# A change to a kernel

A Trainium2 kernel in Tile for eight cores. Each change is traced through the code before it is run; then its result is given, and at the end why.

## The inputs

From the reference program:

~~~python
D_MODEL = 1024
BATCH = 1
SEQ = 1024
DEPTH = 1
D_MIX = D_MODEL
D_A = D_MIX // 2
D_B = D_MIX - D_A
CHUNK = 128
H_A = 4
HD_A = D_A // H_A
H_B = 4
HD_B = D_B // H_B
CONV_W = 31
D_FF = 4 * D_MODEL
IN_COLS = 2 * D_A + 2 * D_B
EPS = 1e-6
DEPTH_2 = 2
N_A_LAYERS = DEPTH_2 // 2
N_B_LAYERS = DEPTH_2 - N_A_LAYERS
QB = 128
DA_HEAD_DIM = 64
DA_HEADS = D_MODEL // (2 * DA_HEAD_DIM)
DA_QK = DA_HEADS * 2 * DA_HEAD_DIM
DA_V = DA_HEADS * 2 * DA_HEAD_DIM
DA_IN = 2 * DA_QK + DA_V + DA_V
LAMBDA_INIT = tuple(0.8 - 0.6 * math.exp(-0.3 * l) for l in range(N_A_LAYERS))
SB_HEAD_DIM = 64
SB_HEADS = D_MODEL // SB_HEAD_DIM
SB_W = SB_HEADS * SB_HEAD_DIM
SB_IN = SB_W + SB_W
ROPE_THETA = 500000.0
ROT_DIM = DA_HEAD_DIM // 4
RMS_EPS = 1e-6
_drawn_inputs = setup_float32
def setup_float32(seed=0):
    out = dict(first_inputs(seed))
    for name, value in second_inputs(seed + 1).items():
        if name != "x":
            out[name + "_2"] = value
    return out
def setup_float32(seed=0):
    import zlib
    import numpy as np
    out = dict(_drawn_inputs(seed))
    spreads = {}
    factors = {'sgu_ln_g': 3.856,
     'sgu_ln_b': 8.0,
     'conv_ln_b': 4.939,
     'a_norm_2': 4.021,
     'a_q_norm_2': 8.0,
     'a_k_norm_2': 8.0,
     'a_lq1_2': 7.542,
     'a_lk1_2': 5.4,
     'a_lk2_2': 4.772,
     'a_subln_2': 6.245,
     'kv_norm_2': 7.005,
     'b_norm_2': 7.102}
    for name, (base, spread) in spreads.items():
        noise = np.random.default_rng([zlib.crc32(name.encode()), seed]).standard_normal(out[name].shape)
        drawn = base * np.exp(spread * noise) if base else spread * noise
        out[name] = __import__('jax').numpy.asarray(drawn.astype(out[name].dtype))
    for name, factor in factors.items():
        out[name] = (out[name] * factor).astype(out[name].dtype)
    return out
def setup_inputs():
    return {k: jnp.asarray(v).astype(jnp.bfloat16) for k, v in setup_float32(0).items()}
~~~

## The kernel

This version passes the check below. Parts that the changes do not touch are left out, as marked.

~~~python
import math
import numpy as np
import concourse.bass as bass
import concourse.tile as tile
from concourse import mybir
from concourse.kernels.custom_comms.mesh import (
    tile_mesh_allgather_device,
    tile_mesh_alltoall_device,
)
F32 = mybir.dt.float32
BF = mybir.dt.bfloat16
FH = mybir.dt.float16
ACT = mybir.ActivationFunctionType
ALU = mybir.AluOpType
AX = mybir.AxisListType
P = 128
EPS = 1e-6
LAMBDA_INIT = 0.8 - 0.6 * math.exp(0.0)
# ... lines 19 to 22 left out
def kernel(tc: tile.TileContext, ins: dict, outs: list) -> None:
# ... lines 24 to 31 left out
    cs_t = nc.inline_tensor(np.ascontiguousarray(cs))
# ... lines 33 to 37 left out
    masks_np = np.concatenate(
# ... lines 39 to 45 left out
        axis=1,
# ... lines 47 to 49 left out
    with ExitStack() as ctx:
        const = ctx.enter_context(tc.sbuf_pool(name="const", bufs=1))
        wp = ctx.enter_context(tc.sbuf_pool(name="wp", bufs=10))
# ... lines 53 to 61 left out
        eye = const.tile([P, P], F32, name="eye")
# ... lines 63 to 65 left out
        def bcast(name, src, n):
            t = const.tile([P, n], BF, name=name)
            nc.sync.dma_start(out=t[:], in_=src.partition_broadcast(P))
            return t
        def wcols(src, c0, n=512, eng=None):
            t = wp.tile([P, 8, n], BF, name="w")
            (eng or nc.sync).dma_start(
                out=t[:], in_=src[:, c0 : c0 + n].rearrange("(k p) c -> p k c", p=P)
            )
            return t
        g1 = bcast("g1", ins["norm1_g"][0], 1024)
        w_in = ins["w_in"][0]
        w_gate = wcols(w_in, 1536)
        w_val = wcols(w_in, 1024)
        rowc = const.tile([1, 1024], BF, name="rowc")
        nc.sync.dma_start(out=rowc[:, 0:512], in_=ins["conv_b"][0:1, :])
        nc.sync.dma_start(out=rowc[:, 512:1024], in_=ins["sgu_b"][0:1].rearrange("o h t -> o (h t)"))
        vec = const.tile([8, P], BF, name="vec")
        nc.sync.dma_start(out=vec[0:4, :], in_=ins["conv_ln_g"][0].rearrange("(a b) -> a b", b=P))
        nc.sync.dma_start(out=vec[4:8, :], in_=ins["conv_ln_b"][0].rearrange("(a b) -> a b", b=P))
        w_v = wcols(w_in, 512)
        sg = bcast("sg", ins["sgu_ln_g"][0], 512)
        sb = bcast("sb", ins["sgu_ln_b"][0], 512)
        sw = const.tile([P, 4, P], BF, name="sw")
        nc.sync.dma_start(out=sw[:], in_=ins["sgu_w"][0].rearrange("h t s -> t h s"))
        masks = const.tile([P, 5 * P], F32, name="masks")
        nc.sync.dma_start(out=masks[:], in_=masks_t[:, :])
        w_u = wcols(w_in, 0)
        w_o = [wcols(ins["w_out"][0], 512 * i) for i in range(2)]
        g2 = bcast("g2", ins["norm2_g"][0], 1024)
        eyeb = const.tile([P, P], BF, name="eyeb")
        nc.vector.tensor_copy(eyeb[:], eye[:])
        eyeh = const.tile([P, P], FH, name="eyeh")
        nc.vector.tensor_copy(eyeh[:], eye[:])
        ones = const.tile([1, P], BF, name="ones")
        nc.vector.memset(ones[:], 1.0)
        mhalf = const.tile([P, 64], F32, name="mhalf")
        nc.vector.memset(mhalf[:], -0.5)
        st = ctx.enter_context(tc.sbuf_pool(name="st", bufs=4))
        def rsqrt(dst, src, scale, n, parts=P):
            t = st.tile([P, n], F32, name="rs_t", tag=f"rs{n}")
            nc.vector.tensor_scalar(t[:parts], src, scale, EPS, op0=ALU.mult, op1=ALU.add)
            nc.gpsimd.tensor_tensor(out=dst, in0=t[:parts], in1=mhalf[:parts, 0:n], op=ALU.pow)
        def rms_rstd(src, scratch, n, parts=P, name="rr"):
            ss = st.tile([P, 1], F32, name="ss", tag="ss")
            nc.scalar.activation(scratch, src, ACT.Square, accum_out=ss[:parts])
            r = st.tile([P, 1], F32, name="rstd", tag="rstd")
            rsqrt(r[:parts], ss[:parts], 1.0 / n, 1, parts)
# ... lines 114 to 122 left out
        with ExitStack() as pa:
            wk = pa.enter_context(tc.sbuf_pool(name="wkA", bufs=1))
            ps = pa.enter_context(tc.psum_pool(name="psA", bufs=1))
            mixh = wk.tile([P, 8, P], BF, name="mixh")
            mixl = wk.tile([P, 8, P], BF, name="mixl")
            mh2 = mixh[:].rearrange("p a b -> p (a b)")
            ml2 = mixl[:].rearrange("p a b -> p (a b)")
            pcw = ps.tile([P, 4, 32], BF, name="pcw", tag="tp", bufs=2)
            for h in range(4):
                nc.tensor.transpose(pcw[:, h, 0:31], cw[:, h * P : (h + 1) * P], eyeb[0:31, 0:31])
            cwT = const.tile([P, 4, 32], F32, name="cwT")
            nc.scalar.activation(cwT[:, :, 0:31], pcw[:, :, 0:31], ACT.Copy, scale=0.5)
# ... lines 135 to 139 left out
            for q in range(2):
                sl = slice(512 * q, 512 * q + 512)
                nc.vector.scalar_tensor_tensor(h1[:, sl], xb[:, sl], r1[:], g1[:, sl], op0=ALU.mult, op1=ALU.mult)
            hh = wk.tile([32, 1024], F32, name="hh", tag="t1024", bufs=2)
            nc.vector.scalar_tensor_tensor(hh[:], xh[:], rh[0:32], g1[0:32, :], op0=ALU.mult, op1=ALU.mult)
            hTh = wk.tile([P, 8, 160], BF, name="hTh")
            hTl = wk.tile([P, 8, 160], BF, name="hTl")
            for q in range(2):
                pt = ps.tile([P, 4, P], F32, name="pt", tag="tp", bufs=2)
                for k in range(4):
                    nc.tensor.transpose(pt[:, k, :], h1[:, (4 * q + k) * P : (4 * q + k + 1) * P], eye[:])
                sl = slice(4 * q, 4 * q + 4)
                nc.scalar.copy(hTh[:, sl, 32:160], pt[:])
                nc.vector.tensor_tensor(hTl[:, sl, 32:160], pt[:], hTh[:, sl, 32:160], op=ALU.subtract)
            pth = ps.tile([P, 8, 32], F32, name="pth", tag="tp", bufs=2)
            for k in range(8):
                nc.tensor.transpose(pth[:, k, :], hh[:, k * P : (k + 1) * P], eye[0:32, 0:32])
            nc.scalar.copy(hTh[:, :, 0:32], pth[:])
            nc.vector.tensor_tensor(hTl[:, :, 0:32], pth[:], hTh[:, :, 0:32], op=ALU.subtract)
            diag = wk.tile([P, 4, 31, P], FH, name="diag")
            for h in range(4):
                for k in range(31):
                    if k % 8 == 7:
                        nc.gpsimd.tensor_scalar(diag[:, h, k, :], eyeh[:], cwT[:, h, k : k + 1], None, op0=ALU.mult)
                    elif k % 3 == 1:
                        nc.scalar.activation(diag[:, h, k, :], eyeh[:], ACT.Copy, scale=cwT[:, h, k : k + 1])
                    else:
                        nc.vector.tensor_scalar(diag[:, h, k, :], eyeh[:], cwT[:, h, k : k + 1], None, op0=ALU.mult)
            gT = wk.tile([P, 4, 160], FH, name="gT")
            for q in range(2):
                pva = ps.tile([P, 2, 160], F32, name="pva", tag="mm", bufs=4)
                pga = ps.tile([P, 2, 160], F32, name="pga", tag="mm", bufs=4)
                for dst, w in ((pga, w_gate), (pva, w_val)):
                    for j in range(2):
                        c = (2 * q + j) * P
                        for k in range(8):
                            nc.tensor.matmul(dst[:, j, :], w[:, k, c : c + P], hTh[:, k, :], start=(k == 0), stop=False)
                            nc.tensor.matmul(dst[:, j, :], w[:, k, c : c + P], hTl[:, k, :], start=False, stop=(k == 7))
                tg = wk.tile([P, 2, 160], F32, name="tg", bufs=2)
                nc.scalar.activation(tg[:], pga[:], ACT.Tanh, scale=0.5)
# ... lines 180 to 185 stand in the diff
                for k in range(31):
                    nc.tensor.matmul(
# ... lines 188 to 193 stand in the diff
                nc.tensor.matmul(pv[:], hTl[:, k, 32:160], w_v[:, k, :], start=False, stop=(k == 7))
            vg = wk.tile([P, 512], F32, name="vg", tag="t512", bufs=4)
            nc.scalar.activation(vg[:], pv[:], ACT.Gelu)
            vst = st.tile([P, 6], F32, name="vst")
            nc.vector.bn_stats(vst[:], vg[:])
            vmv = st.tile([P, 2], F32, name="vmv")
            nc.vector.bn_aggr(vmv[:], vst[:])
            vr = st.tile([P, 1], F32, name="vr")
            rsqrt(vr[:], vmv[:, 1:2], 1.0, 1)
            vn = wk.tile([P, 512], F32, name="vn", tag="t512", bufs=4)
            nc.vector.tensor_scalar(vn[:], vg[:], vmv[:, 0:1], vr[:], op0=ALU.subtract, op1=ALU.mult)
            nc.vector.tensor_tensor(vn[:], vn[:], sg[:], op=ALU.mult)
            nc.vector.tensor_tensor(vn[:], vn[:], sb[:], op=ALU.add)
            vh = wk.tile([P, 512], BF, name="vh")
# ... lines 208 to 253 stand in the diff
                    nc.tensor.matmul(pu[:, j, :], w_u[:, k, j * P : (j + 1) * P], hTh[:, k, 32:160], start=(k == 0), stop=False)
                    nc.tensor.matmul(pu[:, j, :], w_u[:, k, j * P : (j + 1) * P], hTl[:, k, 32:160], start=False, stop=(k == 7))
            uT = wk.tile([P, 512], F32, name="uT")
            nc.scalar.activation(uT[:], pu[:].rearrange("p a b -> p (a b)"), ACT.Gelu)
            pm = ps.tile([P, 512], F32, name="pm", tag="mm", bufs=4)
            nc.tensor.matmul(pm[:], ones[:], rowc[:, 512:1024], start=True, stop=False, skip_group_check=True)
            for h in range(4):
                sl = slice(h * P, (h + 1) * P)
                nc.tensor.matmul(pm[:, sl], vh[:, sl], wT[:, h, :], start=False, stop=False, skip_group_check=True)
                nc.tensor.matmul(pm[:, sl], vl[:, sl], wT[:, h, :], start=False, stop=True, skip_group_check=True)
            av = wk.tile([P, 512], F32, name="av", tag="t512", bufs=4)
            nc.vector.tensor_tensor(av[:], uT[:], pm[:], op=ALU.mult)
            nc.scalar.copy(mh2[:, 0:512], av[:])
            nc.vector.tensor_tensor(ml2[:, 0:512], av[:], mh2[:, 0:512], op=ALU.subtract)
            x1 = keep.tile([P, 1024], F32, name="x1")
            for n in range(2):
                py = ps.tile([P, 512], F32, name="py", tag="y", bufs=2)
                for k in (4, 5, 6, 7, 0, 1, 2, 3):
# ... lines 272 to 305 stand in the diff
                nc.scalar.activation(junk[:, sl], x1[:, sl], ACT.Square, accum_out=s2[:, q : q + 1])
            s2s = st.tile([P, 1], F32, name="s2s")
            nc.vector.tensor_tensor(s2s[:], s2[:, 0:1], s2[:, 1:2], op=ALU.add)
            r2 = st.tile([P, 1], F32, name="r2")
            rsqrt(r2[:], s2s[:], 1.0 / 1024, 1)
            h2 = wk.tile([P, 1024], FH, name="h2")
            h2T = wk.tile([P, 8, P], FH, name="h2T")
            for q in range(2):
                sl = slice(512 * q, 512 * q + 512)
                nc.vector.scalar_tensor_tensor(h2[:, sl], x1[:, sl], r2[:], g2[:, sl], op0=ALU.mult, op1=ALU.mult)
                pt2 = ps.tile([P, 4, P], FH, name="pt2", tag="tp", bufs=2)
# ... lines 317 to 320 left out
                else:
                    nc.scalar.copy(h2T[:, 4 * q : 4 * q + 4, :], pt2[:])
            py0 = ps.tile([P, 512], F32, name="py0", tag="y", bufs=2)
            py1 = ps.tile([P, 512], F32, name="py1", tag="y", bufs=2)
            fT = [None] * 8
            wf2 = [None] * 8
            def ff1(c):
                w1 = wcols(ins["w_ff1"][0], 512 * c)
                w2 = wp.tile([P, 4, 1024], BF, name="w")
                nc.sync.dma_start(
                    out=w2[:], in_=ins["w_ff2"][0][512 * c : 512 * c + 512, :].rearrange("(f p) d -> p f d", p=P)
                )
                wf2[c] = w2
                pf = ps.tile([P, 4, P], F32, name="pf", tag="mm", bufs=4)
                for j in range(4):
                    for k in range(8):
                        nc.tensor.matmul(pf[:, j, :], w1[:, k, j * P : (j + 1) * P], h2T[:, k, :], start=(k == 0), stop=(k == 7))
                rl = wk.tile([P, 512], F32, name="rl", tag="t512", bufs=4)
                pf2 = pf[:].rearrange("p a b -> p (a b)")
                nc.scalar.activation(rl[:], pf2, ACT.Relu, scale=0.125)
                t = wk.tile([P, 4, P], FH, name="fT", bufs=3)
                nc.vector.tensor_tensor(t[:].rearrange("p a b -> p (a b)"), rl[:], rl[:], op=ALU.mult)
                fT[c] = t
            def ff2(c):
                for j, n in [(j, n) for j in range(4) for n in range(2)] if c < 7 else [(j, n) for n in range(2) for j in range(4)]:
                    nc.tensor.matmul(
# ... lines 347 to 359 stand in the diff
                nc.sync.dma_start(
                    out=aw[:, :, j * P : (j + 1) * P],
                    in_=ins["a_w_in_2"][0][:, bass.ds(pid * 128 + j * 1024, 128)].rearrange("(k p) c -> p k c", p=P),
                )
            x2 = wk.tile([P, 1024], F32, name="x2", tag="t1024", bufs=2)
            x3 = keep.tile([P, 1024], F32, name="x3")
            ha = wk.tile([P, 1024], F32, name="ha", tag="t1024", bufs=2)
            s4 = st.tile([P, 2, 2], F32, name="s4")
            for n, py in ((0, py0), (1, py1)):
                sl = slice(n * 512, (n + 1) * 512)
                nc.vector.scalar_tensor_tensor(x2[:, sl], py[:], 64.0, x1[:, sl], op0=ALU.mult, op1=ALU.add)
                nc.scalar.activation(junk[:, sl], x2[:, sl], ACT.Square, accum_out=s4[:, 0, n : n + 1])
                nc.vector.tensor_tensor(x3[:, sl], x2[:, sl], gf[:, sl], op=ALU.mult)
                nc.scalar.activation(junk[:, sl], x3[:, sl], ACT.Square, accum_out=s4[:, 1, n : n + 1])
            for n in range(2):
                sl = slice(n * 512, (n + 1) * 512)
                nc.vector.tensor_tensor(ha[:, sl], x3[:, sl], ga[:, sl], op=ALU.mult)
            s42 = st.tile([P, 2], F32, name="s42")
            nc.vector.tensor_reduce(s42[:], s4[:], axis=AX.X, op=ALU.add)
            m2 = st.tile([P, 2], F32, name="m2")
            nc.vector.tensor_scalar(m2[:, 0:1], s42[:, 0:1], 1.0 / 1024, EPS, op0=ALU.mult, op1=ALU.add)
            em = st.tile([P, 1], F32, name="em")
            nc.vector.tensor_scalar(em[:], m2[:, 0:1], EPS, None, op0=ALU.mult)
            nc.vector.scalar_tensor_tensor(m2[:, 1:2], s42[:, 1:2], 1.0 / 1024, em[:], op0=ALU.mult, op1=ALU.add)
            rr = st.tile([P, 2], F32, name="rr")
            nc.gpsimd.tensor_tensor(out=rr[:], in0=m2[:], in1=mhalf[:, 0:2], op=ALU.pow)
            haT = [keep.tile([P, 8, P], FH, name=f"haT{a}") for a in range(2)]
            for q in range(2):
                sl = slice(q * 512, (q + 1) * 512)
                nc.vector.tensor_scalar(ha[:, sl], ha[:, sl], rr[:, 1:2], None, op0=ALU.mult)
                pt = ps.tile([P, 4, P], F32, name="pt", tag="tp", bufs=2)
                for k in range(4):
                    nc.tensor.transpose(pt[:, k, :], ha[:, (4 * q + k) * P : (4 * q + k + 1) * P], eye[:])
                sl = slice(4 * q, 4 * q + 4)
                nc.scalar.copy(haT[0][:, sl, :], pt[:])
                nc.vector.tensor_tensor(haT[1][:, sl, :], pt[:], haT[0][:, sl, :], op=ALU.subtract)
            nc.scalar.activation(x3[:], x3[:], ACT.Copy, scale=rr[:, 0:1])
        x4 = keep.tile([P, 1024], F32, name="x4")
        with ExitStack() as pb:
            wk = pb.enter_context(tc.sbuf_pool(name="wkB", bufs=1))
            ps1 = ExitStack()
            ps = ps1.enter_context(tc.psum_pool(name="psB", bufs=1))
            hall = [wk.tile([P, 8, 8, P], FH, name=f"hall{a}") for a in range(2)]
            gather2(
# ... lines 404 to 420 stand in the diff
                        first_mm.append(mm)
            def stage_lo(i):
# ... lines 423 to 496 stand in the diff
                nc.vector.reciprocal(lr[:, 0:1], ls[:, 1:2])
# ... lines 498 to 504 stand in the diff
                at, le = ats[i]
                pta = ps.tile([P, 8, P], FH, name="pta", tag="pta", bufs=1)
# ... lines 507 to 513 stand in the diff
                po = ps.tile([P, P], F32, name="po", tag="po", bufs=1)
                for j in range(i + 1):
                    nc.tensor.matmul(po[:], aT[:, j, :], vv[:, j, :], start=(j == 0), stop=(j == i))
                so = wk.tile([P, P], FH, name="so", bufs=2)
                sso = st.tile([P, 1], F32, name="sso")
                nc.scalar.activation(so[:], po[:], ACT.Square, accum_out=sso[:])
                nc.vector.scalar_tensor_tensor(sso[:], sso[:], 1.0 / P, le[:], op0=ALU.mult, op1=ALU.add)
# ... lines 521 to 550 stand in the diff
            stage_b(4)
            for t in range(5, 11):
                if t < 8:
                    stage_b(t)
                if t - 2 in ons and t - 2 > 3:
                    stage_d(t - 2, ons[t - 2])
                if t - 1 < 8:
                    ons[t - 1] = stage_c(t - 1)
            def after(dma):
                tc.add_manual_dep(
                    dma.ins, first_mm[0].ins.name,
# ... lines 562 to 564 left out
            for lst, src in ((w_ao, "a_w_out_2"), (w_bo, "b_w_out_2")):
                for nn in range(2):
                    t = wp.tile([P, 8, 512], BF, name="w")
                    after(nc.sync.dma_start(
                        out=t[:], in_=ins[src][0][:, nn * 512 : nn * 512 + 512].rearrange("(k p) c -> p k c", p=P)))
                    lst.append(t)
            kvw = wp.tile([P, 8, 512], BF, name="w")
            for j in range(2):
                after(nc.sync.dma_start(
                    out=kvw[:, :, j * P : (j + 1) * P],
                    in_=ins["w_kv_2"][:, bass.ds(pid * 128 + j * 1024, 128)].rearrange("(k p) c -> p k c", p=P),
                ))
                after(nc.sync.dma_start(
                    out=kvw[:, :, (2 + j) * P : (3 + j) * P],
                    in_=ins["b_w_in_2"][0][:, bass.ds(pid * 128 + j * 1024, 128)].rearrange("(k p) c -> p k c", p=P),
                ))
            pg = ps.tile([P, 16], BF, name="pg", tag="po", bufs=1)
            nc.tensor.transpose(pg[:], gains2[:], eyeb[0:16, 0:16])
            gT2 = const.tile([P, 16], F32, name="gT2")
            nc.scalar.copy(gT2[:], pg[:])
            kvh = wp.tile([P, 8, 512], FH, name="w")
# ... lines 586 to 588 left out
            oall = wk.tile([P, 8, P], FH, name="oall")
            tile_mesh_alltoall_device(tc, oall[:], oT[:], replica_groups=GROUPS)
            junk = hall[0][:, 0, :, :].rearrange("p k c -> p (k c)")
            s5 = st.tile([P, 2], F32, name="s5")
            for nn in range(2):
                py = ps.tile([P, 512], F32, name="pyB", tag="s", bufs=3)
                for k in range(8):
                    nc.tensor.matmul(py[:], oall[:, k, :], w_ao[nn][:, k, :], start=(k == 0), stop=(k == 7))
                sl = slice(nn * 512, (nn + 1) * 512)
                nc.vector.tensor_tensor(x4[:, sl], py[:], x3[:, sl], op=ALU.add)
                nc.scalar.activation(junk[:, sl], x4[:, sl], ACT.Square, accum_out=s5[:, nn : nn + 1])
            s5s = st.tile([P, 1], F32, name="s5s")
            nc.vector.tensor_tensor(s5s[:], s5[:, 0:1], s5[:, 1:2], op=ALU.add)
            rb = st.tile([P, 1], F32, name="rb")
            rsqrt(rb[:], s5s[:], 1.0 / 1024, 1)
            hb = wk.tile([P, 1024], FH, name="hb", tag="oall")
            hbT = [keep.tile([P, 4, P], FH, name=f"hbT{q}") for q in range(2)]
            for q in range(2):
                sl = slice(q * 512, (q + 1) * 512)
                nc.vector.tensor_scalar(hb[:, sl], x4[:, sl], rb[:], None, op0=ALU.mult)
                pt2 = ps.tile([P, 4, P], FH, name="pt2b", tag="pta" if q else "po", bufs=1)
                for k in range(4):
                    nc.tensor.transpose(pt2[:, k, :], hb[:, (4 * q + k) * P : (4 * q + k + 1) * P], eyeh[:])
                nc.scalar.copy(hbT[q][:], pt2[:])
        with ExitStack() as pcx:
            wk = pcx.enter_context(tc.sbuf_pool(name="wkC", bufs=1))
            ps = pcx.enter_context(tc.psum_pool(name="psC", bufs=1))
            hall = [wp.tile([P, 8, 4, P], FH, name="w") for q in range(2)]
# ... lines 617 to 620 left out
            kT = wk.tile([P, 1024], FH, name="kT")
            qz = wk.tile([P, 2, 1024], FH, name="qz")
            nc.vector.memset(qz[:], 0.0)
            vz = wk.tile([P, 8, 2, P], FH, name="vz")
            nc.vector.memset(vz[:], 0.0)
            sgT = wk.tile([P, 1024], FH, name="sgT")
# ... lines 627 to 629 left out
            def part(key, q):
                c0, c = key
                if q == 0:
                    pjs[key] = ps.tile([P, 512], F32, name="pj", tag="pz", bufs=8)
                for k in range(4):
                    nc.tensor.matmul(
                        pjs[key][:], kvh[:, 4 * q + k, c0 : c0 + P], hall[q][:, 4 * c : 4 * c + 4, k, :],
# ... lines 637 to 639 left out
            def zunit(c, j, h):
                qs, qe = max(c * 512, j * P), (c + 1) * 512
                n = qe - qs
                pz = ps.tile([P, 512], F32, name="pz", tag="pz", bufs=8)
                nc.tensor.matmul(
                    pz[:, 0:n], kT[:, j * P : (j + 1) * P], qz[:, h, qs:qe], start=True, stop=(j < 4 * c), skip_group_check=True
                )
                if j >= 4 * c:
                    nc.tensor.matmul(pz[:, 0:P], eyeb[:], maskb[:, 3 * P : 4 * P], start=False, stop=True, skip_group_check=True)
                lt = wk.tile([P, n], BF, name=f"L{c}{j}{h}")
                bt = wk.tile([P, n], BF, name=f"B{c}{j}{h}")
                t = wk.tile([P, 512], F32, name="spl", bufs=4)
                nc.scalar.activation(t[:, 0:n], pz[:, 0:n], ACT.Softplus)
                nc.vector.tensor_tensor(bt[:], pz[:, 0:n], t[:, 0:n], op=ALU.subtract)
# ... lines 654 to 658 left out
            for c in range(2):
                cs_ = slice(c * 512, (c + 1) * 512)
# ... lines 661 to 687 left out
            for c in range(2):
                tg = wk.tile([P, 512], F32, name="tgC", bufs=1)
# ... lines 690 to 741 left out
            for nn in range(2):
# ... lines 743 to 745 left out
                sl = slice(nn * 512, (nn + 1) * 512)
                nc.vector.tensor_tensor(xo[nn][:], py[:], x4[:, sl], op=ALU.add)
                tile_mesh_allgather_device(tc, fin[nn][:], xo[nn][:], "R p f -> S p R f", replica_groups=GROUPS)
            for nn in range(2):
                sl = slice(nn * 512, (nn + 1) * 512)
                nc.sync.dma_start(out=out[0][:, sl].rearrange("(r p) d -> p r d", p=P), in_=fin[nn][:])
~~~

## The check

Each version is built for the chip and then run in the instruction-level simulator with its race detector on. The run must end, and the outputs must be finite and agree with the reference within bounds. A version can fail by a data race, a semaphore race, a deadlock, NaN or inf, wrong values, a read of memory that it has not written, or a refusal by the build. The simulator fills memory that was never written with NaN and refuses most reads of bytes that still belong to an earlier tile. Tile gives a tile its slot at its first write; tiles of one tag take their slots in the order in which the code first writes them, while other ready work may be reordered; a deadlock over slots is found when the kernel is built.

## Change 1, to the kernel above

~~~diff
--- before.py
+++ after.py
@@ -180,6 +180,10 @@
                 nc.vector.scalar_tensor_tensor(
                     gT[:, 2 * q : 2 * q + 2, :], tg[:], 1.0, pva[:], op0=ALU.add, op1=ALU.mult
                 )
+            pvc = ps.tile([P, 8], BF, name="pvc", tag="tp", bufs=2)
+            nc.tensor.transpose(pvc[:], vec[:], eyeb[0:8, 0:8])
+            vecT = const.tile([P, 8], F32, name="vecT")
+            nc.scalar.activation(vecT[:], pvc[:], ACT.Copy, scale=0.5)
             pc = ps.tile([P, 512], F32, name="pc", tag="mm", bufs=4)
             nc.tensor.matmul(pc[:], ones[:], rowc[:, 0:512], start=True, stop=False, skip_group_check=True)
             for h in range(4):
@@ -188,6 +192,42 @@
                         pc[:, h * P : (h + 1) * P], gT[:, h, k + 2 : k + 130], diag[:, h, k, :],
                         start=False, stop=(k == 30), skip_group_check=True,
                     )
+            cst = st.tile([P, 4, 6], F32, name="cst")
+            cmv = st.tile([P, 4, 2], F32, name="cmv")
+            for h in range(4):
+                nc.vector.bn_stats(cst[:, h, :], pc[:, h * P : (h + 1) * P])
+                nc.vector.bn_aggr(cmv[:, h, :], cst[:, h, :])
+            cr = st.tile([P, 4], F32, name="cr")
+            rsqrt(cr[:], cmv[:, :, 1], 1.0, 4)
+            zc = wk.tile([P, 512], F32, name="zc", tag="t512", bufs=4)
+            for h in range(4):
+                sl = slice(h * P, (h + 1) * P)
+                nc.vector.tensor_scalar(zc[:, sl], pc[:, sl], cmv[:, h, 0:1], cr[:, h : h + 1], op0=ALU.subtract, op1=ALU.mult)
+            pzt = ps.tile([P, 4, P], F32, name="pzt", tag="tp", bufs=2)
+            yb = wk.tile([P, 512], F32, name="yb", tag="t512", bufs=4)
+            for h in range(4):
+                nc.tensor.transpose(pzt[:, h, :], zc[:, h * P : (h + 1) * P], eye[:])
+            for h in range(4):
+                nc.vector.tensor_scalar(
+                    yb[:, h * P : (h + 1) * P], pzt[:, h, :], vecT[:, h : h + 1], vecT[:, 4 + h : 5 + h],
+                    op0=ALU.mult, op1=ALU.add,
+                )
+            tb = wk.tile([P, 512], F32, name="tb", tag="t512", bufs=4)
+            nc.scalar.activation(tb[:], yb[:], ACT.Tanh)
+            ob = wk.tile([P, 512], F32, name="ob", tag="t512", bufs=4)
+            nc.vector.scalar_tensor_tensor(ob[:], tb[:], 1.0, yb[:], op0=ALU.add, op1=ALU.mult)
+            nc.scalar.copy(mh2[:, 512:1024], ob[:])
+            nc.vector.tensor_tensor(ml2[:, 512:1024], ob[:], mh2[:, 512:1024], op=ALU.subtract)
+            ptw = ps.tile([P, 512], BF, name="ptw", tag="tp", bufs=2)
+            wT = const.tile([P, 4, P], BF, name="wT")
+            for h in range(4):
+                nc.tensor.transpose(ptw[:, h * P : (h + 1) * P], sw[:, h, :], eyeb[:])
+            for h in range(4):
+                nc.vector.tensor_tensor(
+                    wT[:, h, :], ptw[:, h * P : (h + 1) * P], masks[:, 4 * P : 5 * P], op=ALU.mult
+                )
+            maskb = const.tile([P, 4 * P], BF, name="maskb")
+            nc.gpsimd.tensor_copy(maskb[:], masks[:, 0 : 4 * P])
             pv = ps.tile([P, 512], F32, name="pv", tag="mm", bufs=4)
             for k in range(8):
                 nc.tensor.matmul(pv[:], hTh[:, k, 32:160], w_v[:, k, :], start=(k == 0), stop=False)
@@ -208,46 +248,6 @@
             vl = wk.tile([P, 512], BF, name="vl")
             nc.scalar.copy(vh[:], vn[:])
             nc.vector.tensor_tensor(vl[:], vn[:], vh[:], op=ALU.subtract)
-            pvc = ps.tile([P, 8], BF, name="pvc", tag="tp", bufs=2)
-            nc.tensor.transpose(pvc[:], vec[:], eyeb[0:8, 0:8])
-            vecT = const.tile([P, 8], F32, name="vecT")
-            nc.scalar.activation(vecT[:], pvc[:], ACT.Copy, scale=0.5)
-            cst = st.tile([P, 4, 6], F32, name="cst")
-            cmv = st.tile([P, 4, 2], F32, name="cmv")
-            for h in range(4):
-                nc.vector.bn_stats(cst[:, h, :], pc[:, h * P : (h + 1) * P])
-                nc.vector.bn_aggr(cmv[:, h, :], cst[:, h, :])
-            cr = st.tile([P, 4], F32, name="cr")
-            rsqrt(cr[:], cmv[:, :, 1], 1.0, 4)
-            zc = wk.tile([P, 512], F32, name="zc", tag="t512", bufs=4)
-            for h in range(4):
-                sl = slice(h * P, (h + 1) * P)
-                nc.vector.tensor_scalar(zc[:, sl], pc[:, sl], cmv[:, h, 0:1], cr[:, h : h + 1], op0=ALU.subtract, op1=ALU.mult)
-            pzt = ps.tile([P, 4, P], F32, name="pzt", tag="tp", bufs=2)
-            yb = wk.tile([P, 512], F32, name="yb", tag="t512", bufs=4)
-            for h in range(4):
-                nc.tensor.transpose(pzt[:, h, :], zc[:, h * P : (h + 1) * P], eye[:])
-            for h in range(4):
-                nc.vector.tensor_scalar(
-                    yb[:, h * P : (h + 1) * P], pzt[:, h, :], vecT[:, h : h + 1], vecT[:, 4 + h : 5 + h],
-                    op0=ALU.mult, op1=ALU.add,
-                )
-            tb = wk.tile([P, 512], F32, name="tb", tag="t512", bufs=4)
-            nc.scalar.activation(tb[:], yb[:], ACT.Tanh)
-            ob = wk.tile([P, 512], F32, name="ob", tag="t512", bufs=4)
-            nc.vector.scalar_tensor_tensor(ob[:], tb[:], 1.0, yb[:], op0=ALU.add, op1=ALU.mult)
-            nc.scalar.copy(mh2[:, 512:1024], ob[:])
-            nc.vector.tensor_tensor(ml2[:, 512:1024], ob[:], mh2[:, 512:1024], op=ALU.subtract)
-            ptw = ps.tile([P, 512], BF, name="ptw", tag="tp", bufs=2)
-            wT = const.tile([P, 4, P], BF, name="wT")
-            for h in range(4):
-                nc.tensor.transpose(ptw[:, h * P : (h + 1) * P], sw[:, h, :], eyeb[:])
-            for h in range(4):
-                nc.vector.tensor_tensor(
-                    wT[:, h, :], ptw[:, h * P : (h + 1) * P], masks[:, 4 * P : 5 * P], op=ALU.mult
-                )
-            maskb = const.tile([P, 4 * P], BF, name="maskb")
-            nc.gpsimd.tensor_copy(maskb[:], masks[:, 0 : 4 * P])
             pu = ps.tile([P, 4, P], F32, name="pu", tag="mm", bufs=4)
             for j in range(4):
                 for k in range(8):
@@ -272,34 +272,6 @@
                     nc.tensor.matmul(py[:], mixh[:, k, :], w_o[n][:, k, :], start=(k == 4), stop=False)
                     nc.tensor.matmul(py[:], mixl[:, k, :], w_o[n][:, k, :], start=False, stop=(k == 3))
                 nc.vector.tensor_tensor(x1[:, n * 512 : (n + 1) * 512], py[:], xb[:, n * 512 : (n + 1) * 512], op=ALU.add)
-            cst_cs = const.tile([P, 8, 32], F32, name="cst_cs")
-            nc.sync.dma_start(out=cst_cs[:].rearrange("p a b -> p (a b)"), in_=cs_t[:, :])
-            qkg_b = const.tile([P, 2, 64], BF, name="qkg_b")
-            nc.sync.dma_start(out=qkg_b[:, 0, :], in_=ins["a_q_norm_2"][0].partition_broadcast(P))
-            nc.sync.dma_start(out=qkg_b[:, 1, :], in_=ins["a_k_norm_2"][0].partition_broadcast(P))
-            subg = bcast("subg", ins["a_subln_2"][0], 128)
-            lamv = const.tile([P, 4, 64], BF, name="lamv")
-            for j, nm in enumerate(("a_lq1_2", "a_lk1_2", "a_lq2_2", "a_lk2_2")):
-                nc.sync.dma_start(out=lamv[:, j, :], in_=ins[nm][0].partition_broadcast(P))
-            gains2 = const.tile([16, P], BF, name="gains2")
-            nc.sync.dma_start(out=gains2[0:8, :], in_=ins["kv_norm_2"][:].rearrange("(a b) -> a b", b=P))
-            nc.sync.dma_start(out=gains2[8:16, :], in_=ins["b_norm_2"][0].rearrange("(a b) -> a b", b=P))
-            lp = const.tile([P, 2, 64], F32, name="lp")
-            lsum = const.tile([P, 2], F32, name="lsum")
-            for j in range(2):
-                nc.vector.tensor_tensor(lp[:, j, :], lamv[:, 2 * j, :], lamv[:, 2 * j + 1, :], op=ALU.mult)
-            nc.vector.tensor_reduce(lsum[:], lp[:], axis=AX.X, op=ALU.add)
-            lexp = const.tile([P, 2], F32, name="lexp")
-            nc.scalar.activation(lexp[:], lsum[:], ACT.Exp)
-            nlam = const.tile([P, 1], F32, name="nlam")
-            nc.vector.tensor_tensor(nlam[:], lexp[:, 1:2], lexp[:, 0:1], op=ALU.subtract)
-            nc.vector.tensor_scalar(nlam[:], nlam[:], -LAMBDA_INIT, None, op0=ALU.add)
-            mneg = const.tile([P, 1], F32, name="mneg")
-            nc.vector.tensor_reduce(mneg[:], lsum[:], axis=AX.X, op=ALU.max)
-            nc.vector.tensor_scalar(mneg[:], mneg[:], 0.0, -1.0, op0=ALU.max, op1=ALU.mult)
-            nc.vector.tensor_scalar(qkg_b[:, 0, :], qkg_b[:, 0, :], 0.125, None, op0=ALU.mult)
-            subh = const.tile([P, P], F32, name="subh")
-            nc.vector.tensor_scalar(subh[:], subg[:], 0.5 * (1.0 - LAMBDA_INIT), None, op0=ALU.mult)
             s2 = st.tile([P, 2], F32, name="s2")
             for q in range(2):
                 sl = slice(512 * q, 512 * q + 512)
@@ -347,13 +319,48 @@
                         (py0, py1)[n][:], fT[c][:, j, :], wf2[c][:, j, n * 512 : (n + 1) * 512],
                         start=(c == 0 and j == 0), stop=(c == 7 and j == 3),
                     )
+            cst_cs = const.tile([P, 8, 32], F32, name="cst_cs")
+            qkg_b = const.tile([P, 2, 64], BF, name="qkg_b")
+            lamv = const.tile([P, 4, 64], BF, name="lamv")
+            gains2 = const.tile([16, P], BF, name="gains2")
+            late = [
+                (cst_cs[:].rearrange("p a b -> p (a b)"), cs_t[:, :]),
+                (qkg_b[:, 0, :], ins["a_q_norm_2"][0].partition_broadcast(P)),
+                (qkg_b[:, 1, :], ins["a_k_norm_2"][0].partition_broadcast(P)),
+            ] + [
+                (lamv[:, j, :], ins[nm][0].partition_broadcast(P))
+                for j, nm in enumerate(("a_lq1_2", "a_lk1_2", "a_lq2_2", "a_lk2_2"))
+            ] + [
+                (gains2[0:8, :], ins["kv_norm_2"][:].rearrange("(a b) -> a b", b=P)),
+                (gains2[8:16, :], ins["b_norm_2"][0].rearrange("(a b) -> a b", b=P)),
+            ]
             ff1(0)
             for c in range(1, 8):
                 ff1(c)
                 ff2(c - 1)
+                for dst_, src_ in late[2 * c - 2 : 2 * c]:
+                    nc.sync.dma_start(out=dst_, in_=src_)
+                if c == 6:
+                    subg = bcast("subg", ins["a_subln_2"][0], 128)
                 if c == 5:
                     gf = bcast("gf", ins["final_g"][:], 1024)
                     ga = bcast("ga", ins["a_norm_2"][0], 1024)
+            lp = const.tile([P, 2, 64], F32, name="lp")
+            lsum = const.tile([P, 2], F32, name="lsum")
+            for j in range(2):
+                nc.vector.tensor_tensor(lp[:, j, :], lamv[:, 2 * j, :], lamv[:, 2 * j + 1, :], op=ALU.mult)
+            nc.vector.tensor_reduce(lsum[:], lp[:], axis=AX.X, op=ALU.add)
+            lexp = const.tile([P, 2], F32, name="lexp")
+            nc.scalar.activation(lexp[:], lsum[:], ACT.Exp)
+            nlam = const.tile([P, 1], F32, name="nlam")
+            nc.vector.tensor_tensor(nlam[:], lexp[:, 1:2], lexp[:, 0:1], op=ALU.subtract)
+            nc.vector.tensor_scalar(nlam[:], nlam[:], -LAMBDA_INIT, None, op0=ALU.add)
+            mneg = const.tile([P, 1], F32, name="mneg")
+            nc.vector.tensor_reduce(mneg[:], lsum[:], axis=AX.X, op=ALU.max)
+            nc.vector.tensor_scalar(mneg[:], mneg[:], 0.0, -1.0, op0=ALU.max, op1=ALU.mult)
+            nc.vector.tensor_scalar(qkg_b[:, 0, :], qkg_b[:, 0, :], 0.125, None, op0=ALU.mult)
+            subh = const.tile([P, P], F32, name="subh")
+            nc.vector.tensor_scalar(subh[:], subg[:], 0.5 * (1.0 - LAMBDA_INIT), None, op0=ALU.mult)
             ff2(7)
             aw = wp.tile([P, 8, 512], BF, name="w")
             for j in range(4):
@@ -404,17 +411,15 @@
                 [hall[a][:].rearrange("p r k c -> p r (k c)") for a in range(2)],
                 [haT[a][:].rearrange("p k c -> p (k c)") for a in range(2)],
             )
-            kk = wp.tile([P, 4, 1024], BF, name="w")
-            kkT, klT = kk[:, 0:2, :], kk[:, 2:4, :]
-            nc.vector.memset(klT[64:128, 0, :], 0.0)
-            nc.vector.memset(klT[0:64, 1, :], 0.0)
+            qkT = [wp.tile([P, 4, 6, P], BF, name="w") for _ in range(2)]
+            pks, ons = {}, {}
             vv = wk.tile([P, 8, P], FH, name="vv")
             oT = wk.tile([P, 8, P], FH, name="oT")
             first_mm = []
-            qqTs, sgls, ats = {}, {}, {}
+            sgls, ats = {}, {}
             pps = {}
             def stage_hi(i):
-                pps[i] = ps.tile([P, 512], F32, name="pp", tag="s" if i == 2 else "pp", bufs=3 if i == 2 else 2)
+                pps[i] = ps.tile([P, 512], F32, name="pp", tag="pp", bufs=3)
                 for k in range(8):
                     mm = nc.tensor.matmul(pps[i][:], hall[0][:, i, k, :], aw[:, k, :], start=(k == 0), stop=False, skip_group_check=True)
                     if not first_mm:
@@ -423,74 +428,69 @@
                 pp = pps[i]
                 for k in range(8):
                     nc.tensor.matmul(pp[:, 0:256], hall[1][:, i, k, :], aw[:, k, 0:256], start=False, stop=(k == 7), skip_group_check=True)
-                pq = wk.tile([P, 512], F32, name="pq", bufs=2)
-                nc.scalar.copy(pq[:], pp[:])
-                sq = wk.tile([P, 256], F32, name="sq", bufs=1)
-                nc.scalar.activation(sq[:], pq[:, 0:256], ACT.Square)
-                ssq = st.tile([P, 4], F32, name="ssq")
-                nc.vector.tensor_reduce(ssq[:], sq[:].rearrange("p (a b) -> p a b", b=64), axis=AX.X, op=ALU.add)
-                rq = st.tile([P, 4], F32, name="rq")
-                rsqrt(rq[:], ssq[:], 1.0 / 64, 4)
-                qn = wk.tile([P, 4, 64], F32, name="qn", bufs=3)
-                for a in range(4):
-                    nc.vector.scalar_tensor_tensor(
-                        qn[:, a, :], pq[:, a * 64 : (a + 1) * 64], rq[:, a : a + 1], qkg_b[:, a // 2, :],
-                        op0=ALU.mult, op1=ALU.mult,
-                    )
-                rt = wk.tile([P, 4, 32], F32, name="rt", bufs=2)
-                csb = cst_cs[:, i : i + 1, 0:16].to_broadcast([P, 4, 16])
-                nc.gpsimd.tensor_tensor(out=rt[:, :, 0:16], in0=qn[:, :, 0:16], in1=csb, op=ALU.mult)
+            def stage_n(i):
+                pq = wk.tile([P, 2, 512], F32, name="pq", bufs=2)
+                for b in range(2):
+                    nc.scalar.copy(pq[:, b, :], pps[i + b][:])
+                qn = wk.tile([P, 2, 4, 64], F32, name="qn", bufs=2)
+                nc.scalar.activation(qn[:].rearrange("p r a b -> p r (a b)"), pq[:, :, 0:256], ACT.Square)
+                ssq = st.tile([P, 2, 4], F32, name="ssq")
+                nc.vector.tensor_reduce(ssq[:], qn[:], axis=AX.X, op=ALU.add)
+                rq = st.tile([P, 2, 4], F32, name="rq")
+                rsqrt(rq[:].rearrange("p a b -> p (a b)"), ssq[:].rearrange("p a b -> p (a b)"), 1.0 / 64, 8)
+                pqv = pq[:, :, 0:256].rearrange("p r (a b) -> p r a b", b=64)
+                for b in range(2):
+                    nc.vector.tensor_tensor(qn[:, b], pqv[:, b], rq[:, b, :].unsqueeze(2).to_broadcast([P, 4, 64]), op=ALU.mult)
+                    nc.vector.tensor_tensor(
+                        qn[:, b].rearrange("p (t c) b -> p t c b", c=2), qn[:, b].rearrange("p (t c) b -> p t c b", c=2),
+                        qkg_b[:].unsqueeze(2).to_broadcast([P, 2, 2, 64]), op=ALU.mult)
+                rt = wk.tile([P, 2, 4, 32], F32, name="rt", bufs=1)
+                def csb(c0, n):
+                    return cst_cs[:, i : i + 2, c0 : c0 + n].unsqueeze(2).to_broadcast([P, 2, 4, n])
+                nc.gpsimd.tensor_tensor(out=rt[:, :, :, 0:16], in0=qn[:, :, :, 0:16], in1=csb(0, 16), op=ALU.mult)
+                nc.gpsimd.tensor_tensor(out=rt[:, :, :, 16:24], in0=qn[:, :, :, 8:16], in1=csb(16, 8), op=ALU.mult)
+                nc.gpsimd.tensor_tensor(out=rt[:, :, :, 24:32], in0=qn[:, :, :, 0:8], in1=csb(24, 8), op=ALU.mult)
+                nc.gpsimd.tensor_tensor(out=qn[:, :, :, 0:16], in0=rt[:, :, :, 0:16], in1=rt[:, :, :, 16:32], op=ALU.add)
+                pk = wk.tile([P, 2, 6, 2, 64], BF, name="pk", bufs=2)
+                nc.scalar.copy(pk[:, :, 0:2, 0, :], qn[:, :, 0:2, :])
+                nc.vector.tensor_tensor(pk[:, :, 0:2, 1, :], qn[:, :, 0:2, :], pk[:, :, 0:2, 0, :], op=ALU.subtract)
+                for b in range(2):
+                    kd = qn[:, b, 2:4, :].unsqueeze(2).to_broadcast([P, 2, 2, 64])
+                    nc.scalar.copy(pk[:, b, 2:4, :, :], kd)
+                    nc.vector.tensor_tensor(pk[:, b, 4:6, :, :], kd, pk[:, b, 2:4, :, :], op=ALU.subtract)
+                nc.scalar.copy(vv[:, i : i + 2, :], pq[:, :, 256:384])
+                tg = wk.tile([P, 2, P], F32, name="tgB", bufs=1)
+                nc.scalar.activation(tg[:], pq[:, :, 384:512], ACT.Tanh, scale=0.5)
+                sgl = wk.tile([P, 2, P], F32, name="sgl", bufs=4)
                 nc.gpsimd.tensor_tensor(
-                    out=rt[:, :, 16:24], in0=qn[:, :, 8:16],
-                    in1=cst_cs[:, i : i + 1, 16:24].to_broadcast([P, 4, 8]), op=ALU.mult)
-                nc.gpsimd.tensor_tensor(
-                    out=rt[:, :, 24:32], in0=qn[:, :, 0:8],
-                    in1=cst_cs[:, i : i + 1, 24:32].to_broadcast([P, 4, 8]), op=ALU.mult)
-                nc.gpsimd.tensor_tensor(out=qn[:, :, 0:16], in0=rt[:, :, 0:16], in1=rt[:, :, 16:32], op=ALU.add)
-                pk = wk.tile([P, 10, 64], BF, name="pk", bufs=3)
-                nc.scalar.copy(pk[:, 0:4:3, :], qn[:, 0:2, :])
-                nc.scalar.copy(pk[:, 4:8:2, :], qn[:, 2:4, :])
-                nc.gpsimd.tensor_copy(pk[:, 5:8:2, :], qn[:, 2:4, :])
-                nc.vector.tensor_tensor(pk[:, 1:3, :], qn[:, 0:2, :], pk[:, 0:4:3, :], op=ALU.subtract)
-                nc.vector.tensor_tensor(pk[:, 8:10, :], qn[:, 2:4, :], pk[:, 4:8:2, :], op=ALU.subtract)
-                nc.scalar.copy(vv[:, i, :], pq[:, 256:384])
-                tg = wk.tile([P, P], F32, name="tgB", bufs=2)
-                nc.scalar.activation(tg[:], pq[:, 384:512], ACT.Tanh, scale=0.5)
-                sgl = wk.tile([P, P], F32, name="sgl", bufs=8)
-                nc.gpsimd.tensor_tensor(out=sgl[:], in0=pq[:, 384:512], in1=subh[:], op=ALU.mult)
+                    out=sgl[:], in0=pq[:, :, 384:512], in1=subh[:].unsqueeze(1).to_broadcast([P, 2, P]), op=ALU.mult)
                 nc.vector.scalar_tensor_tensor(sgl[:], tg[:], 1.0, sgl[:], op0=ALU.add, op1=ALU.mult)
-                sgls[i] = sgl
-                return pk
-            def stage_t(i, pk):
-                ptq = ps.tile([P, 5, P], BF, name="ptq", tag="ptq", bufs=1)
-                for a in range(5):
-                    nc.tensor.transpose(ptq[:, a, :], pk[:, 2 * a : 2 * a + 2, :].rearrange("p a b -> p (a b)"), eyeb[:])
-                qqT = wk.tile([P, 2, P], BF, name="qqT", bufs=8)
-                ksl = slice(i * P, (i + 1) * P)
-                nc.scalar.copy(qqT[:], ptq[:, 0:2, :])
-                nc.vector.tensor_copy(kkT[:, :, ksl], ptq[:, 2:4, :])
-                nc.scalar.copy(klT[0:64, 0, ksl], ptq[0:64, 4, :])
-                nc.scalar.copy(klT[64:128, 1, ksl], ptq[64:128, 4, :])
-                qqTs[i] = qqT
+                for b in range(2):
+                    sgls[i + b] = sgl[:, b, :]
+                    pks[i + b] = pk[:, b]
+            def stage_t(i):
+                ptq = ps.tile([P, 6, P], BF, name="ptq", tag="ptq", bufs=1)
+                for a in range(6):
+                    nc.tensor.transpose(ptq[:, a, :], pks[i][:, a].rearrange("p a b -> p (a b)"), eyeb[:])
+                nc.scalar.copy(qkT[i // 4][:, i % 4], ptq[:])
             def stage_b(i):
-                qqT = qqTs[i]
                 n = (i + 1) * P
                 pr = []
                 ls = st.tile([P, 2], F32, name="ls")
                 for c in range(2):
-                    s = ps.tile([P, 512 if i < 4 else 1024], F32, name="s", tag="s", bufs=3)
+                    s = ps.tile([P, 512 if i < 4 else 1024], F32, name="s", tag="s", bufs=2 if i < 4 else 3)
                     for b0 in range(0, n, 512):
                         b1 = min(n, b0 + 512)
                         last = b1 == n
-                        nc.tensor.matmul(s[:, b0:b1], qqT[:, c, :], kkT[:, c, b0:b1], start=True, stop=False, skip_group_check=True)
-                        nc.tensor.matmul(s[:, b0:b1], qqT[:, c, :], klT[:, c, b0:b1], start=False, stop=not last, skip_group_check=True)
+                        nc.tensor.matmul(s[:, b0:b1], qkT[i // 4][:, i % 4, c, :], qkT[b0 // 512][:, 0 : (b1 - b0) // P, 2 + c, :], start=True, stop=False, skip_group_check=True)
+                        nc.tensor.matmul(s[:, b0:b1], qkT[i // 4][:, i % 4, c, :], qkT[b0 // 512][:, 0 : (b1 - b0) // P, 4 + c, :], start=False, stop=not last, skip_group_check=True)
                         if last:
                             nc.tensor.matmul(s[:, n - P : n], eyeb[:], maskb[:, 0:P], start=False, stop=True, skip_group_check=True)
                     mx = st.tile([P, 1], F32, name="mx")
                     nc.vector.tensor_reduce(mx[:], s[:, 0:n], axis=AX.X, op=ALU.max, negate=True)
                     if c == 0:
                         nc.vector.tensor_tensor(mx[:], mx[:], mneg[:], op=ALU.add)
-                    pe = wk.tile([P, 1024], FH, name="pe", bufs=4)
+                    pe = wk.tile([P, 1024], FH, name="pe", bufs=5)
                     nc.scalar.activation(pe[:, 0:n], s[:, 0:n], ACT.Exp, bias=mx[:], accum_out=ls[:, c : c + 1])
                     pr.append(pe)
                 lr = st.tile([P, 2], F32, name="lr")
@@ -498,7 +498,7 @@
                 nc.vector.scalar_tensor_tensor(lr[:, 0:1], lr[:, 0:1], ls[:, 0:1], nlam[:], op0=ALU.mult, op1=ALU.mult)
                 le = st.tile([P, 1], F32, name="le", bufs=6)
                 nc.vector.scalar_tensor_tensor(le[:], ls[:, 0:1], EPS, ls[:, 0:1], op0=ALU.mult, op1=ALU.mult)
-                at = wk.tile([P, 1024], FH, name="at", bufs=2)
+                at = pr[1]
                 nc.vector.scalar_tensor_tensor(at[:, 0:n], pr[1][:, 0:n], lr[:, 0:1], pr[0][:, 0:n], op0=ALU.mult, op1=ALU.add)
                 ats[i] = (at, le)
             def stage_c(i):
@@ -507,7 +507,7 @@
                 for j in range(i + 1):
                     nc.tensor.transpose(pta[:, j, :], at[:, j * P : (j + 1) * P], eyeh[:])
                 aT = wk.tile([P, 8, P], FH, name="aT", bufs=2)
-                if i % 2:
+                if i > 3 or i % 2:
                     nc.scalar.copy(aT[:, 0 : i + 1, :], pta[:, 0 : i + 1, :])
                 else:
                     nc.vector.tensor_copy(aT[:, 0 : i + 1, :], pta[:, 0 : i + 1, :])
@@ -521,30 +521,39 @@
                 ros = st.tile([P, 1], F32, name="ros")
                 nc.gpsimd.tensor_tensor(out=ros[:], in0=sso[:], in1=mhalf[:, 0:1], op=ALU.pow)
                 on = wk.tile([P, P], FH, name="on", bufs=2)
-                nc.vector.scalar_tensor_tensor(on[:], po[:], ros[:], sgls[i][:], op0=ALU.mult, op1=ALU.mult)
+                nc.vector.scalar_tensor_tensor(on[:], po[:], ros[:], sgls[i], op0=ALU.mult, op1=ALU.mult)
                 return on
             def stage_d(i, on):
                 pot = ps.tile([P, P], FH, name="pot", tag="po", bufs=1)
                 nc.tensor.transpose(pot[:], on[:], eyeh[:])
                 nc.scalar.copy(oT[:, i, :], pot[:])
-            pks, ons = {}, {}
             for i in range(3):
                 stage_hi(i)
-            for i in range(3):
-                pks[i] = stage_lo(i)
-            stage_t(0, pks[0])
-            for t in range(3, 8):
-                stage_hi(t)
-                pks[t] = stage_lo(t)
-                stage_t(t - 2, pks[t - 2])
-                if t < 7:
-                    stage_b(t - 3)
-                if t >= 5:
-                    stage_d(t - 5, ons[t - 5])
-                if t >= 4:
-                    ons[t - 4] = stage_c(t - 4)
-            stage_t(6, pks[6])
-            stage_t(7, pks[7])
+            for i in range(2):
+                stage_lo(i)
+            stage_n(0)
+            for i in (2, 4, 6):
+                if i > 2:
+                    stage_hi(i)
+                stage_lo(i)
+                stage_hi(i + 1)
+                stage_lo(i + 1)
+                stage_n(i)
+                stage_t(i - 2)
+                if i > 2:
+                    stage_b(i - 3)
+                stage_t(i - 1)
+                if i > 2:
+                    ons[i - 4] = stage_c(i - 4)
+                    ons[i - 3] = stage_c(i - 3)
+                if i < 6:
+                    stage_b(i - 2)
+                else:
+                    stage_d(0, ons[0])
+                    stage_d(1, ons[1])
+            stage_t(6)
+            stage_t(7)
+            stage_d(2, ons[2])
             stage_d(3, ons[3])
             ps1.close()
             ps = pb.enter_context(tc.psum_pool(name="psB2", bufs=1))
~~~

### Trace

1. Hunks in order.
 - Conv block (`pvc`, `vecT`, `cst`, `cmv`, `zc`, `pzt`, `yb`, `tb`, `ob`, `ptw`, `wT`, `maskb`) moves ahead of `pv`. It touches tags `tp` (2), `mm` (4), `t512` (4) and the upper half of `mixh`/`mixl`.
 - Small loads and lambda arithmetic (`cst_cs`, `qkg_b`, `lamv`, `gains2`, `subg`, `lp`…`subh`) move from before `s2` into and after the `ff1`/`ff2` loop, with a list `late`.
 - `kk`/`klT` are replaced by two `qkT` tiles of tag `w`; `pp` gets 3 buffers.
 - `stage_lo` is split, and `stage_n` normalises two row blocks at once; `pk`, `pq`, `qn`, `rt`, `sgl` are paired.
 - `stage_t` makes six transposes into `ptq`; `stage_b` reads `qkT`, `s` drops to 2 buffers for i < 4, `pe` rises to 5, and `at = pr[1]`.
 - `stage_c` changes its copy engine and uses `sgls[i]` as a slice.
 - The driver loop is rewritten, with `stage_d` at new places.

2. Conv block. Does anything read a name before its write? `vec`, `sw`, `masks`, `eyeb` are loaded or made before the phase; `pc` is written just above `cst`; `wT` and `vh`, `vl` all precede `pm`. `t512` first writes now run `zc, yb, tb, ob, vg, vn, av`. When `vg` needs a slot, `zc` ends with the `pzt` transposes, which wait on nothing later. `mm` order is `pva, pga, pva, pga, pc, pv, pu, pm`; `pc` takes a slot freed by the first `pga`/`pva`. `tp` order is `pvc, pzt, ptw`, each read soon after. Closed by `nc.vector.tensor_scalar(zc[:, sl], pc[:, sl], ...)`, which is the last reader of `pc`.

3. `late` has 3 + 4 + 2 = 9 entries. Slices `late[2 * c - 2 : 2 * c]` give c=1: 0..1, c=4: 6..7, c=5: entry 8, c=6 and 7: none. All nine are issued. `subg` is loaded at c=6, before `subh`. `lp` reads `lamv` after the loop, `gains2` is read at `pg`, `cst_cs` in `stage_n`. No byte is read before its DMA in code order, and Tile adds the waits.

4. PSUM in `psB`. `pp` 3 banks, `s` 2 (512 fp32 is 2048 B), `ptq` 6·128·2 = 1536 B so 1, `pta` 1, `po` 1: 8 in all, which are the eight banks the Trainium skill gives per partition. `psB2` opens after `ps1.close()`; only i ≥ 4 asks for 1024-wide `s`. Calls before the close are `stage_b(0)` at i=2, `stage_b(1)` and `stage_b(2)` at i=4, `stage_b(3)` at i=6. All are below 4, so it fits.

5. SBUF of `wkB`, changes per partition: `pq` +4096, `sq` −1024, `qn` +1024, `rt` 0, `pk` 6144 − 3840 = +2304, `tgB` 0, `sgl` 0, `qqT` −4096, `pe` +2048, `at` −4096. The sum is +256 B, plus about 128 B for tag `rs8`. Growth is small and the full total cannot be formed. `qkT` is 4·6·128·2 = 6144 B, inside the 8192 B slot of tag `w`.

6. Does `wp` with 10 slots hold? In phase B: `aw`, two `qkT`, two `w_ao`, two `w_bo`, `kvw`, `kvh` make 9, with the feed-forward weights finished by `ff2(7)`. It holds.

7. Values in `stage_t`/`stage_b`. `pk` slots 0..1 are [q_hi; q_lo], slots 2..3 [k_hi; k_hi], slots 4..5 [k_lo; k_lo]. Block j lies in `qkT[j // 4][:, j % 4]`. The two products give (q_hi+q_lo)·k_hi and (q_hi+q_lo)·k_lo, which is the full product and needs no zeroed half. `stage_b(1)` reads `0 : 2` of `qkT[0]`, written by `stage_t(0)` and `stage_t(1)`, both done in code before it. `stage_b(3)` at i=6 needs block 3: `stage_t(3)` ran at i=4. No unwritten read here.

8. Rotation of paired tiles. `pp`: 0,1,2 fill three slots; `stage_n(0)` frees 0 and 1 before `hi(3)`. `pk` has 2 pairs: `stage_n(4)` needs pair 0, freed by `stage_t(0)` and `stage_t(1)` at i=2. `sgl` has 4 pairs and four tiles. `pe` has 5: at most two waiting `pr[1]` tiles plus two new ones. `at` over `pr[1]` is elementwise on one-to-one addresses, fp16 with three operands, so there is no shifted overlap. `GpSimd` operands in `stage_n` are all SBUF.

9. Driver by hand for `on` (tag `on`, `bufs=2`) and tag `po` (`bufs=1`, shared by `po` and `pot`).
 - i=2: `stage_b(0)`; no `stage_c`.
 - i=4: `stage_c(0)` writes `po0`, then `on0` into the first `on` slot; `stage_c(1)` writes `po1`, `on1` into the second. Then `if i < 6: stage_b(i - 2)`, with no `stage_d`.
 - i=6: `ons[i - 4] = stage_c(i - 4)` is `stage_c(2)`, then `stage_c(3)`, and only then `stage_d(0, ons[0])` and `stage_d(1, ons[1])`.
 Code order of first writes in tag `po` is therefore po0, po1, po2, po3, pot0, pot1.

10. Can `on2` get a slot? Both slots are held by `on0` and `on1`. The only reader of `on0` is `nc.tensor.transpose(pot[:], on[:], eyeh[:])` in `stage_d(0)`; the only reader of `on1` is the same line in `stage_d(1)`. So `on2` waits on the transpose into `pot0` or `pot1`.

11. Can that transpose be pulled ahead, as other ready work may be? It first-writes `pot0` in tag `po`, with one slot, after `po2` and `po3` in that tag's order. `po2` is last read by `nc.vector.scalar_tensor_tensor(on[:], po[:], ros[:], sgls[i], ...)`, which is the first write of `on2`. The circle is: `on2` waits for `on0` to be read; that read waits for `po`'s slot behind `po3`; `po3` waits for `po2` to be released; `po2` waits for `on2` to be written. Reordering cannot break it, since first writes of one tag keep code order.

12. Could an early release save it? The old loop had `stage_d(t - 5, ...)` ahead of `stage_c(t - 4)`, so at most one `on` was outstanding when the next was made. In the new loop two are outstanding and `on` still has `bufs=2`; the diff leaves `on = wk.tile([P, P], FH, name="on", bufs=2)` as it was. No other code reads or releases `on0`. The circle stands.

13. Remaining place: the t loop after the close calls `stage_d(t - 2)` before `stage_c(t - 1)`, so there `on` rotates freely; `stage_d(2)` and `stage_d(3)` precede the close.

14. Weighing: steps 2 to 8 show no ordering, value, space or operand fault. Steps 9 to 12 give a slot cycle between tags `on` and `po` that does not depend on timing, and the build finds such a cycle before any simulation. The forecast is a deadlock over slots at `stage_c(2)`.

Verdict before the run: it deadlocks (chance of passing: 4 in 100).

### Result

The version deadlocked.

~~~text
concourse.bass_interp.DeadlockException: Deadlock detected!
Tile on_1796 (needed by I-1797, InstTensorScalarPtr from kernel.py::524) is waiting for a slot of tag 'on' (without tag= or offset=, a tile's tag is its name) of pool 'wkB' (bufs=2); all of that tag's slots are held by on_1631, on_1647.
Tile po_1805 (needed by I-1806, InstMatmult from kernel.py::516) is waiting for a slot of tag 'po' (without tag= or offset=, a tile's tag is its name) of pool 'psB' (bufs=1); all of that tag's slots are held by po_1786.
If the tiles on a line above must be live at the same time, raise bufs= for their tag or give some of them another tag.
Core 0, ins I-1807, InstMatmult from kernel.py::516 deadlocked waiting for instruction I-1806, InstMatmult from kernel.py::516 to start in instruction I-1807
Core 0, ins I-1808, InstMatmult from kernel.py::516 deadlocked waiting for instruction I-1807, InstMatmult from kernel.py::516 to start in instruction I-1808
Core 0, ins I-1812, InstActivation from kernel.py::519 deadlocked waiting for instruction I-1809, InstMatmult from kernel.py::516 to complete in instruction I-1812
Core 0, ins I-1813, InstTensorScalarPtr from kernel.py::520 deadlocked waiting for instruction I-1812, InstActivation from kernel.py::519 to complete in instruction I-1813
Core 0, ins I-1815, InstTensorTensor from kernel.py::522 deadlocked waiting for instruction I-1813, InstTensorScalarPtr from kernel.py::520 to complete in instruction I-1815
Core 0, ins I-1817, InstTensorScalarPtr from kernel.py::524 deadlocked waiting for instruction I-1815, InstTensorTensor from kernel.py::522 to complete in instruction I-1817
Core 0, ins I-1817, InstTensorScalarPtr from kernel.py::524 deadlocked waiting for instruction I-1812, InstActivation from kernel.py::519 to complete in instruction I-1817
Core 0, ins I-1817, InstTensorScalarPtr from kernel.py::524 deadlocked waiting for instruction I-1797, InstTensorScalarPtr from kernel.py::524 to start in instruction I-1817
[cut]
~~~

## Trying a fix

Steps 9 to 12 found it: on_1796 is `on2`, blocked by on_1631 and on_1647 (`on0`, `on1`); po_1805 is `po3`, blocked by po_1786 (`po2`). A repair must read `on0` and `on1` before `stage_c(2)`; moving both `stage_d` calls needs no extra memory.

~~~diff
--- before.py
+++ after.py
@@ -544,4 +544,7 @@
                     stage_b(i - 3)
                 stage_t(i - 1)
+                if i == 6:
+                    stage_d(0, ons[0])
+                    stage_d(1, ons[1])
                 if i > 2:
                     ons[i - 4] = stage_c(i - 4)
@@ -549,7 +552,4 @@
                 if i < 6:
                     stage_b(i - 2)
-                else:
-                    stage_d(0, ons[0])
-                    stage_d(1, ons[1])
             stage_t(6)
             stage_t(7)
~~~

Tag `po` now runs po0, po1, pot0, pot1, po2, po3, pot2, pot3. Both transposes of `on0` and `on1` need only finished work, so `on2` and `on3` find free slots, and `stage_d(2)` and `stage_d(3)` free them before `on4`. No count or byte total changes. The remaining risk is a fault that the stopped build could not show, such as a wrong value; the hand count of the `pe`, `pk`, `pp` and `w` slots shows none. Chance of passing: 88 in 100.

The patched version passed the check.

The run confirms that with both `stage_d` calls moved the build orders everything and the values agree; it was not run on a chip. The patch cures the fault for the check and keeps the change's pairing. It gives up only the place of `stage_d(0)` and `stage_d(1)` behind `stage_c(2)` and `stage_c(3)`. The sentence before the diff that a repair must read `on0` and `on1` before `stage_c(2)` is too strict: by the same rules `on2` needs one of them read before it and `on3` the other, so `stage_d(1)` could also stand between `stage_c(2)` and `stage_c(3)`. Giving tag `on` `bufs=4` is another place to mend, at 512 B more per partition. No run tested either.

## Why change 1 failed

The deciding rule comes from the check's description: tiles of one tag are first written in the order in which the code writes them. Other ready work may be reordered, but a first write of `pot` cannot pass the earlier `po` tiles of its tag. Before the change, `stage_d(t - 5, ons[t - 5])` stood ahead of `stage_c(t - 4)`, which kept both `on` and `po` free in time.

On a chip. The build stops while the instructions are being ordered, so no program exists and nothing reaches a chip.

The trace in hindsight. The forecast was right, and by the real cause. Steps 9 to 11 decided it.

Step 2 is false in "`mm` order is `pva, pga, pva, pga`": the loop `for dst, w in ((pga, w_gate), (pva, w_val))` first writes `pga`, so the order is `pga, pva, pga, pva`. Nothing depended on it.

Step 6's "It holds" rests partly on lines left out. The patched version settles the doubts about `wp`, `pp`, `pk`, `pe` and the PSUM total, since it keeps all of them and passes.

To carry over. When a loop is reordered or regrouped, list the first writes of each tag in code order. Wherever a tag has no free slot for its next tile, check that the last reader of one of the held tiles can run first. Include the slots that this reader itself needs, above all from a shared tag, where the tiles written earlier in the code come first.
